# A change to a kernel

A Trainium2 kernel in raw Bass. Each change is traced through the code before it is run; then its result is given, and at the end why.

## The inputs

From the reference program:

~~~python
D_MODEL = 1024
BATCH = 1
SEQ = 512
DEPTH = 2
HEAD_DIM = 64
GM_GROUPS = 4
GM_CHUNK = 128
GM_WIDTH = GM_GROUPS * HEAD_DIM
DA_HEADS = 4
DA_QK_DIM = HEAD_DIM // 2
DA_V_DIM = HEAD_DIM
DA_QK_WIDTH = DA_HEADS * 2 * DA_QK_DIM
DA_WIDTH = DA_HEADS * DA_V_DIM
NSA_HEADS = 8
NSA_KV_GROUPS = 2
NSA_WIDTH = NSA_HEADS * HEAD_DIM
NSA_KV_WIDTH = NSA_KV_GROUPS * HEAD_DIM
CMP_LEN = 32
CMP_STRIDE = 16
CMP_HIDDEN = 256
SLC_LEN = 64
SLC_TOPK = 16
WIN = 512
FORCE_BONUS = 1000.0
Q_BLOCK = 128
SLC_Q_BLOCK = 64
D_FF = 2816
ROPE_THETA = 10000.0
EPS = 1e-6
N_MOD = 9
D_MIX = GM_WIDTH + DA_WIDTH + NSA_WIDTH
IN_WIDTHS = (GM_WIDTH, GM_WIDTH,
             DA_QK_WIDTH, DA_QK_WIDTH, DA_WIDTH,
             NSA_WIDTH, NSA_KV_WIDTH, NSA_KV_WIDTH, NSA_KV_WIDTH,
             NSA_KV_WIDTH, NSA_KV_WIDTH, NSA_KV_WIDTH, 3 * NSA_HEADS)
D_IN = 2 * GM_WIDTH + 2 * DA_QK_WIDTH + DA_WIDTH + NSA_WIDTH + 6 * NSA_KV_WIDTH + 3 * NSA_HEADS
DEPTH_2 = 1
D_MIX_2 = D_MODEL
def setup_inputs(seed=0):
    out = dict(first_inputs(seed))
    for name, value in second_inputs(seed + 1).items():
        if name != "x":
            out[name + "_2"] = value
    return out
def setup_inputs(seed=0):
    import zlib
    import numpy as np
    out = dict(_drawn_inputs(seed))
    spreads = {}
    factors = {'gm_ln_g': 5.217, 'da_lambda': 8.0, 'da_sub_g': 4.984, 'nsa_cmp_pe': 28.253}
    for name, (base, spread) in spreads.items():
        noise = np.random.default_rng([zlib.crc32(name.encode()), seed]).standard_normal(out[name].shape)
        drawn = base * np.exp(spread * noise) if base else spread * noise
        out[name] = __import__('jax').numpy.asarray(drawn.astype(out[name].dtype))
    for name, factor in factors.items():
        out[name] = (out[name] * factor).astype(out[name].dtype)
    return out
~~~

## The kernel

This version passes the check below. Parts that the changes do not touch are left out, as marked.

~~~python
import math
from contextlib import ExitStack
import numpy as np
import concourse.bass as bass
from concourse import mybir
F32 = mybir.dt.float32
U32 = mybir.dt.uint32
F32R = mybir.dt.float32r
BF16 = mybir.dt.bfloat16
ALU = mybir.AluOpType
ACT = mybir.ActivationFunctionType
X = mybir.AxisListType.X
P = 128
D = 1024
S = 512
L = 2
KD = D // P
TT = S // P
FF = 2816
KF = FF // P
HD = 64
# ... lines 22 to 27 left out
TOP = 16
PH = 8
NSEL = PH * TOP
C_IDENT, C_ONES, C_BLK, C_MASK, C_ROTD, C_ROTN = 0, 128, 256, 384, 512, 640
# ... lines 32 to 35 left out
P_BADA, P_NG, P_LNG, P_BS, P_SUBG, P_LAMV, P_PE, P_ALL = 0, 72, 96, 352, 608, 609, 737, 784
Q_CAW, Q_CAB, Q_NG, Q_NB, Q_PSC, Q_CCW, Q_L1G, Q_L1B, Q_FG, Q_ALL = 0, 62, 64, 66, 68, 70, 76, 84, 92, 112
GU, DQ, DK, NQ, KC, VC, KS, KW, NZ = 0, 2, 4, 6, 10, 12, 14, 15, 16
# ... lines 39 to 61 left out
def semaphores(nc, ctx, names, stage):
    sems = {}
    for n in names.split():
        n, _, many = n.partition("*")
        own = [ctx.enter_context(nc.semaphore(f"{stage}_{n}{k}" if many else f"{stage}_{n}")) for k in range(int(many or 1))]
        sems[n] = own if many else own[0]
    return sems
def zero(sp, sems):
    for own in sems.values():
        for s in own if isinstance(own, list) else [own]:
            sp.sem_clear(s)
class Handover:
    def __init__(self):
        self.before, self.now = None, None
    def take(self, nc, stage, names):
        ctx = ExitStack()
        self.now = (ctx, semaphores(nc, ctx, names, stage))
        return self.now[1]
    def zero_before(self, sp):
        if self.before is not None:
            zero(sp, self.before[1])
    def leave(self):
        if self.before is not None:
            self.before[0].close()
        self.before = self.now
def modulate(nc, T, link, n):
    c = slice(24 * n, 24 * n + 16)
    link(nc.vector.tensor_tensor(T.mod[:, c], T.raw[:, c], T.par[:, P_BADA + 24 * n:P_BADA + 24 * n + 16], ALU.add))
    link(nc.vector.scalar_tensor_tensor(T.gain[:, 8 * n:8 * n + 8], T.mod[:, 24 * n + 8:24 * n + 16], 1.0,
                                        T.par[:, P_NG + 8 * n:P_NG + 8 * n + 8], ALU.add, ALU.mult))
def modulate_gate(nc, T, link, n):
    c = slice(24 * n + 16, 24 * n + 24)
    link(nc.vector.tensor_tensor(T.mod[:, c], T.raw[:, c], T.par[:, P_BADA + 24 * n + 16:P_BADA + 24 * n + 24], ALU.add))
    if n != 1:
        link(nc.vector.tensor_scalar(T.mod[:, c], T.mod[:, c], 0.5, None, ALU.mult))
# ... lines 97 to 145 stand in the diff
            sp.dma_start(T.par[:, P_LNG:], T.d["par"][0][:, P_LNG:]).then_inc(M["lc_rest"], 16)
            sp.dma_start(T.q1[:, :], T.d["q1"]).then_inc(M["lc_rest"], 16)
            for n in (4, 5):
                sp.wait_ge(M["w_in"][n], 16)
            sp.wait_ge(M["lc_rest"], 32)
        @block.scalar
        def _(act):
            act.wait_ge(M["lc_col"], 16)
# ... lines 154 to 217 stand in the diff
                for j in range(TRIO):
                    nc.tensor.matmul(ps[:, j], T.whi[:, j, w], hh[:, k], start=k == 0, stop=False)
                    nc.tensor.matmul(ps[:, j], T.wlo[:, j, w], hh[:, k], start=False, stop=False)
# ... lines 221 to 241 stand in the diff
            link.add(nc.vector.memset(T.eps[:, 0:1], EPS))
            link.add(nc.vector.memset(T.eps[:, 1:2], LN_EPS))
# ... lines 244 to 282 stand in the diff
class Stream:
    def __init__(self, nc, T, M, first):
        self.nc, self.T, self.M, self.first = nc, T, M, first
    def ahead(self, sp=None, act=None, pool=None, pe=None):
        if sp is not None:
            for j in range(2):
                sp.sem_inc(self.M["w_in"][j], 32)
        if act is not None:
            act.sem_inc(self.M["w_hi"], 3)
        if pool is not None:
            pool.sem_inc(self.M["w_lo"], 5)
        if pe is not None:
            pe.sem_inc(self.M["w_mm"], 4)
    def load(self, sp, i, j):
        sp.wait_ge(self.M["w_lo"], i * 4 + j + 1)
        sp.dma_start(self.T.wraw[:, j % 2], self.T.d["wts"][self.first + i * 4 + j]).then_inc(self.M["w_in"][j % 2], 16)
    def landed(self, sp, n):
        sp.wait_ge(self.M["w_in"][n % 2], 16 * (n // 2) + 16)
    def round(self, act, i, j):
        act.wait_ge(self.M["w_in"][j % 2], i * 32 + 16 * (j // 2) + 16)
        act.wait_ge(self.M["w_mm"], i * 4 + j + 1)
        self.nc.scalar.activation(self.T.whi[:, j % 4], self.T.wraw[:, j % 2], ACT.Copy).then_inc(self.M["w_hi"], 1)
    def rest(self, pool, i, j):
        pool.wait_ge(self.M["w_hi"], i * 4 + j + 1)
        self.nc.gpsimd.tensor_tensor(self.T.wlo[:, j % 4], self.T.wraw[:, j % 2], self.T.whi[:, j % 4].bitcast(F32),
                                     ALU.subtract).then_inc(self.M["w_lo"], 1)
# ... lines 309 to 314 left out
    def slices(self, pe, i, j, out, xh, xl, k0, kt, first, last, x_split):
        pe.wait_ge(self.M["w_lo"], i * 4 + j + 3)
# ... lines 317 to 324 left out
    def pair(self, pe, out, xh, xl, x_hi, x_lo, n=0, done=0, order=range(KD)):
        pe.wait_ge(self.M["w_lo"], n + 4)
        for at, k in enumerate(order):
# ... lines 328 to 338 left out
def keep_busy(nc, T, pe, out, n, width=S):
    for _ in range(n):
        nc.tensor.matmul(out[:, 0:width], T.const[:, C_IDENT:C_IDENT + P], T.const[:, 0:width], start=True, stop=True,
                         skip_group_check=True)
HALVES = (slice(0, S // 2), slice(S // 2, S))
class Sums:
    def __init__(self, nc, T, M, acc, sq, ps):
        self.nc, self.T, self.M, self.acc, self.sq, self.ps = nc, T, M, acc, sq, ps
    def square(self, act, o, done):
        act.wait_ge(done, o + 1)
        if o >= 3:
            act.wait_ge(self.M["n_acc"], o - 2)
        out = self.acc if o == 0 else self.sq[:, o % 2]
        if o < KD - 1:
            self.nc.scalar.activation(out, self.T.xT[:, o], ACT.Square).then_inc(self.M["n_sq"], 1)
            return
        for a, t in enumerate(HALVES):
            act.wait_ge(done, o + 1 + a)
            self.nc.scalar.activation(out[:, t], self.T.xT[:, o, t], ACT.Square).then_inc(self.M["n_sq"], 1)
# ... lines 358 to 362 left out
    def total(self, pe, spare):
        pe.wait_ge(self.M["n_acc"], KD - 2)
        token_sums(self.nc, self.T, self.ps, self.acc, True, False)
        for a in range(2):
            pe.wait_ge(self.M["n_sq"], KD + a)
            mm = token_sums(self.nc, self.T, self.ps, self.sq[:, (KD - 1) % 2], False, a == 1, range(2 * a, 2 * a + 2))
        mm.then_inc(self.M["n_sum"], 1)
    def root(self, act):
        act.wait_ge(self.M["n_sum"], 1)
        self.nc.scalar.activation(self.T.root[:, :], self.ps[:, 0:TT], ACT.Sqrt, bias=self.T.eps[:, 0:1]).then_inc(self.M["n_root"], 1)
    def rstd(self, dve):
        dve.wait_ge(self.M["n_root"], 1)
        widen(self.nc, self.T, dve, self.M["n_rstd"])
    def spread(self, pe):
        spread(self.nc, self.T, pe, self.M["n_rstd"], self.T.psN)
def token_sums(nc, T, out, x, first, last, tiles=range(TT)):
    for t in tiles:
        mm = nc.tensor.matmul(out[:, t:t + 1], x[:, t * P:(t + 1) * P], T.const[:, C_ONES:C_ONES + 1],
                              start=first and t == 0, stop=last and t == TT - 1, skip_group_check=True)
    return mm
def widen(nc, T, dve, sem):
    nc.vector.reciprocal(T.inv[:, :], T.root[:, :]).then_inc(sem, 1)
    dve.wait_ge(sem, 1)
    wide = T.wide[:, :].rearrange("p (t m) -> p t m", t=TT)
    for a in range(2):
        nc.vector.tensor_copy(wide[:, 2 * a:2 * a + 2], T.inv[:, 2 * a:2 * a + 2].unsqueeze(2).to_broadcast([P, 2, P])
                              ).then_inc(sem, 1)
def spread(nc, T, pe, sem, out):
    for t in range(TT):
        pe.wait_ge(sem, t // 2 + 2)
        mm = nc.tensor.matmul(out[:, t * P:(t + 1) * P], T.wide[:, t * P:(t + 1) * P], T.const[:, C_IDENT:C_IDENT + P],
                              start=True, stop=True, skip_group_check=True)
    return mm
N_SEMS = "n_u n_hi n_lo "
def norm_split(nc, T, M, u, hi, lo, gain, shift, act=None, dve=None):
    slots = u.shape[1]
    for k in range(KD + 1):
        if act is not None and k < KD:
            act.wait_ge(M["n_u"], k + 1)
            nc.scalar.activation(hi[:, k], u[:, k % slots], ACT.Identity, bias=shift[:, k:k + 1]).then_inc(M["n_hi"], 1)
        if dve is not None:
            if k < KD:
                if slots == 2 and k >= 2:
                    dve.wait_ge(M["n_lo"], k - 1)
                nc.vector.scalar_tensor_tensor(u[:, k % slots], T.xT[:, k], gain[:, k:k + 1], T.psN[:, :],
                                               ALU.mult, ALU.mult).then_inc(M["n_u"], 1)
            if k:
                dve.wait_ge(M["n_hi"], k)
                nc.vector.scalar_tensor_tensor(lo[:, k - 1], u[:, (k - 1) % slots], shift[:, k - 1:k],
                                               hi[:, k - 1].bitcast(F32), ALU.add,
                                               ALU.subtract).then_inc(M["n_lo"], 1)
def split(nc, M, x, hi, lo, dve):
    for k in range(KD):
        dve.wait_ge(M["x_hi"], k + 1)
        nc.vector.tensor_tensor(lo[:, k], x[:, k], hi[:, k].bitcast(F32), ALU.subtract).then_inc(M["x_lo"], 1)
# ... lines 418 to 421 left out
def ffn(nc, T, layer, which):
    begun = layer == 0 and which == 0
    m = 2 * which
    shift, gain = T.mod[:, 24 * m:24 * m + 8], T.gain[:, 8 * m:8 * m + 8]
# ... lines 426 to 428 left out
    EARLY = 0 if which else 7
    ahead = which and layer + 1 < L
    col0, dots = (0, 16 * ahead) if which else (16 + 4 * EARLY, 56 - 4 * EARLY)
    mod_layer = layer + which
    split = ((3, 3, 3, 3, 2, 2, 0, 0) if ahead else (0,) * KD) if which else (4, 4, 4, 4, 4, 4, 4, 0)
    KL = 16
    with ExitStack() as ctx:
        sb = lambda n, s, t=F32: ctx.enter_context(nc.sbuf_tensor(n + T.tag + str(which), s, t))
        with ExitStack() as c2:
            wrow0 = c2.enter_context(nc.sbuf_tensor("m0_wrow" + T.tag + str(which), [P, 16, D], F32))
        ah = sb("f_ah", [P, KL, S], F32R)
        al = sb("f_al", [P, KL, S], F32R)
        with ExitStack() as c2:
            ahe = c2.enter_context(nc.sbuf_tensor("f_ahe" + T.tag + str(which), [P, KF - KL, S], F32R))
            ale = c2.enter_context(nc.sbuf_tensor("f_ale" + T.tag + str(which), [P, KF - KL, S], F32R))
        with ExitStack() as c2:
            erow = c2.enter_context(nc.sbuf_tensor("m_erow" + T.tag + str(which), [P, 2, 2, D], F32))
# ... lines 446 to 452 stand in the diff
        a32 = sb("f_a32", [P, 2, S])
        lt = sb("f_lt", [P, 16])
        some = sb("m_some", [P, 48])
        with ExitStack() as c2:
            hh = c2.enter_context(nc.sbuf_tensor("f_hh" + T.tag + str(which), [P, KD, S], F32R))
            hl = c2.enter_context(nc.sbuf_tensor("f_hl" + T.tag + str(which), [P, KD, S], F32R))
        wrow = sb("m_wrow", [P, 3, 2, D])
        prod = sb("m_prod", [P, D])
# ... lines 461 to 467 stand in the diff
        norm = (nc, T, M, sg, hh, hl, gain, shift)
        with nc.Block() as block:
            @block.sync
            def _(sp):
                T.sems.zero_before(sp)
                W.ahead(sp=sp)
                if begun:
                    for j in range(2):
                        sp.sem_inc(M["w_in"][j], 16)
                if EARLY:
                    def early(i, tiles):
                        for j in tiles:
                            W.load(sp, i, j)
                        for g in range(2):
                            sp.wait_ge(M["m_dot"], i * 4 + 2 * g - 1)
                            sp.dma_start(erow[:, g], T.d["ada"][mod_layer, i * 2 + 8 + g]).then_inc(M["m_early"][g], 16)
                    for g in range(2):
                        sp.dma_start(erow[:, g], T.d["ada"][mod_layer, 8 + g]).then_inc(M["m_early"][g], 16)
# ... lines 486 to 492 left out
                if ahead:
                    sp.dma_start(T.par[:, :], T.d["par"][layer + 1]).then_inc(M["f_par"], 16)
# ... lines 495 to 497 left out
                for o in range(KD):
                    while rows < dots // 2 and 2 * rows < sum(split[:o + 1]):
                        if rows < 3:
                            sp.wait_ge(M["w_mm"], UP + 4)
                        else:
                            sp.wait_ge(M["m_dot"], 4 * EARLY + 2 * (rows - 3) + 3)
                        sp.dma_start(wrow[:, rows % 3], T.d["ada"][mod_layer, col0 // 2 + rows]
                                     ).then_inc(M["m_row"][rows % 3], 16)
# ... lines 506 to 512 left out
            def _(pool):
                W.ahead(pool=pool)
                if begun:
                    pool.sem_inc(M["w_lo"], 1)
# ... lines 517 to 528 left out
            def _(act):
                W.ahead(act=act)
                if begun:
                    act.sem_inc(M["w_hi"], 1)
                else:
                    norm_split(*norm, act=act)
                def silu(i, g):
                    act.wait_ge(M["w_mm"], i * 4 + 2 * g + 5)
                    act.wait_ge(M["f_prod"], i * 2 + g + 1)
                    nc.scalar.activation(sg[:, g], ps[:, 2 * g], ACT.Silu).then_inc(M["f_silu"], 1)
# ... lines 539 to 589 left out
                dve.sem_inc(M["m_dot"], 1)
# ... lines 591 to 657 left out
def proj_mix(nc, T, layer):
    with ExitStack() as ctx:
        M = T.sems.take(nc, "proj_mix", N_SEMS + S_SEMS + "p_rope p_wt p_hi p_lo p_tmm p_tout z_act z_dve "
                                "r_w r_rot r_t1 r_rope r_ch r_var r_root r_tri r_vn r_gelu r_sq r_sg r_y r_sig "
                                "c_w1 c_pe c_zero c_mm1 c_silu c_turn c_hid c_mm2 c_k c_rot")
        sb = lambda n, s, t=F32: ctx.enter_context(nc.sbuf_tensor(n + T.tag, s, t))
        hh = sb("p_hh", [P, KD, S], F32R)
        hl = sb("p_hl", [P, KD, S], F32R)
# ... lines 666 to 686 left out
        psG = ctx.enter_context(nc.psum_tensor("c_psG" + T.tag, [P, S], F32))
        psK = T.psN[:, :].rearrange("p (n c) -> p n c", n=4)
        hidden, turned = psG[:, 0:256], psG[:, 256:512].rearrange("p (a k n) -> p a k n", a=2, k=2)
        act_rows = T.z[:, VC, 256:512]
        chunks = ((0, 512), (512, NTOK - 512))
        shift = T.mod[:, 24:32]
# ... lines 693 to 699 left out
        with nc.Block() as block:
# ... lines 701 to 721 left out
            def _(pool):
                W.ahead(pool=pool)
                def blocks(kv):
                    made = 8 * kv
                    for g in range(2):
                        pool.wait_ge(M["z_dve"], 2 * kv + g + 1)
                        src = T.z[:, (KC, VC)[kv] + g, :].rearrange("p (c l two) -> p l c two", two=2, l=8)
# ... lines 729 to 756 left out
            def _(act):
# ... lines 758 to 771 left out
                for s in range(ROPE0 + 1, PROJ_T + 1):
                    z = Z_ORDER[s - 1]
                    act.wait_ge(M["w_mm"], s + 4)
                    if z >= DQ:
                        scale = 32 ** -0.5 if DQ <= z < DK else 64 ** -0.5 if NQ <= z < NQ + 4 else 1.0
# ... lines 777 to 979 left out
def soft_attention(nc, T):
# ... lines 981 to 985 left out
    SLOTS, LAG = 4, 3
# ... lines 987 to 1000 left out
    with ExitStack() as ctx:
        M = T.sems.take(nc, "soft_attention", "a_s a_nm a_e a_rc a_pr a_ch a_t a_te a_td a_pv a_o "
                                "a_cs a_cm a_ce a_cp a_ct a_cte a_gate b_sq b_sum b_mean b_root b_wide b_mm b_y")
# ... lines 1004 to 1013 left out
        sq = sb("a_sq", [P, 2, S])
        root = sb("a_root", [P, 16])
        rstd = sb("a_rstd", [P, 16])
# ... lines 1017 to 1019 left out
        wide = sb("a_wide", [P, 16, HD])
# ... lines 1021 to 1027 left out
        with nc.Block() as block:
# ... lines 1029 to 1032 left out
            def _(pe):
# ... lines 1034 to 1062 left out
                def values(v):
# ... lines 1064 to 1071 left out
                    for k in range(i + 1):
                        for b in range(1 if da else 2):
                            for r in range(2):
                                c = TD + t * P + 64 * r if da else (TVS, TVW)[b] + 64 * r
                                prob = PT[:, v % 2, r, 0, k] if da else PT[:, v % 2, b, r, k]
                                mm = nc.tensor.matmul(psO[64 * r:64 * r + 64, i * P:(i + 1) * P],
# ... lines 1078 to 1080 left out
                                                      skip_group_check=True)
                    if not da and closes:
                        pe.wait_ge(M["a_cte"], t + 1)
                        mm = nc.tensor.matmul(psO[:, :], T.vcmp[:, :], ctp[:, :], start=False, stop=True,
                                              skip_group_check=True)
# ... lines 1086 to 1209 left out
                def weights(g):
                    da, t, i, s = place(g)
                    q = g % SLOTS
                    dve.wait_ge(M["a_e"], 2 * g + 2)
                    if da:
                        n = P * (i + 1)
                        first = 8 * t + 2 * i + s
                        link(nc.vector.reciprocal(rc[:, q, 1:2], sm[:, q, 1:2]))
                        link(nc.vector.tensor_scalar(rc[:, q, 1:2], rc[:, q, 1:2], nlam[:, 0:1],
                                                     den[:, first:first + 1], ALU.mult, ALU.mult))
                        nc.vector.scalar_tensor_tensor(pb[:, q, 0, 0:n], pb[:, q, 1, 0:n], rc[:, q, 1:2],
                                                       pb[:, q, 0, 0:n], ALU.mult, ALU.add).then_inc(M["a_pr"], 1)
                    else:
                        nc.vector.reciprocal(rc[:, q], sm[:, q]).then_inc(M["a_rc"], 1)
# ... lines 1224 to 1302 left out
        M = T.sems.take(nc, "out_proj", S_SEMS + Q_SEMS + "x_hi x_lo o_res o_pre")
# ... lines 1304 to 1306 left out
        sq = ctx.enter_context(nc.sbuf_tensor("o_sq" + T.tag, [P, 2, S], F32))
        pre = ctx.enter_context(nc.sbuf_tensor("o_pre" + T.tag, [P, 16], F32))
        W = Stream(nc, T, M, at)
        ps = ctx.enter_context(nc.psum_tensor("o_ps" + T.tag, [P, 4, S], F32))
# ... lines 1311 to 1369 left out
def second_mix(nc, T):
# ... lines 1371 to 1373 left out
    PADA, PADP, PADC = 32, 16, 2
# ... lines 1375 to 1377 left out
    scale = HD ** -0.5
# ... lines 1379 to 1389 left out
        M = T.sems.take(nc, "second_mix", S_SEMS + "x_f x_hi x_lo p_wt v_tmm z_act z_dve "
                                "v_w v_pad v_diag v_ch v_conv v_dmm v_dc v_win v_pool v_mu v_cen v_sq v_var v_root v_rcp "
                                "v_nrm v_sc v_y k_c k_s k_sig k_scan k_w k_t k_te k_pv k_o "
                                "o_first o_piv o_low o_res n_acc n_sqa l_part l_mu l_msb l_cen l_cp l_sq l_sum l_var l_pre l_root n_rstd")
# ... lines 1394 to 1400 left out
        sg = sb("m_sg", [P, 2, S])
        chs = sb("m_chs", [P, 2, S])
        stay = sb("k_stay", [P, 2, sum(widths)])
        take = sb("k_take", [P, 2, sum(widths)])
# ... lines 1405 to 1412 left out
        first = sb("v_first", [P, 2, 16])
# ... lines 1414 to 1419 left out
        psD = T.psN
# ... lines 1421 to 1431 left out
        def bank(name):
            return psZ[:, uses.index(name) % 2]
# ... lines 1434 to 1466 left out
                def turn(un):
                    hd, t, r, i, cols = place(un)
                    pe.wait_ge(M["k_w"], un + 1)
                    if un >= 2:
                        pe.wait_ge(M["k_te"], un - 1)
                    for k in range(i + 1):
                        mm = nc.tensor.transpose(psT[:, un % 2, k * P:(k + 1) * P],
                                                 take[:, hd % 2, starts[i] + k * P:starts[i] + (k + 1) * P], ident)
                    mm.then_inc(M["k_t"], 1)
# ... lines 1476 to 1603 left out
                def high(k):
                    nc.scalar.activation(xh[:, k], y[:, k], ACT.Copy).then_inc(M["x_hi"], 1)
# ... lines 1606 to 1714 left out
                def low(k, n):
                    dve.wait_ge(M["x_hi"], KD + n + 1)
                    nc.vector.tensor_tensor(xl[:, k], y[:, k], xh[:, k].bitcast(F32), ALU.subtract).then_inc(M["x_lo"], 1)
# ... lines 1718 to 1862 left out
def flat(tile, row, size, at=0):
    whole = tile[:, :, :].rearrange("p m k -> p (m k)")
    at = row * tile.shape[-1] + at
# ... lines 1866 to 1955 left out
        src = self.T.d["wts"][self.first + n].rearrange("p (a b) -> p a b", a=self.raw(n).shape[1])
# ... lines 1957 to 1970 left out
    def rest(self, pool, n):
        pool.wait_ge(self.M["w_hi"], n + 1)
        hi = self.T.whi[:, self.at(n)].rearrange("p (a b) -> p a b", a=self.raw(n).shape[1])
        lo = self.T.wlo[:, self.at(n)].rearrange("p (a b) -> p a b", a=self.raw(n).shape[1])
        self.nc.gpsimd.tensor_tensor(lo, self.raw(n), hi.bitcast(F32), ALU.subtract).then_inc(self.M["w_lo"], 1)
# ... lines 1976 to 1982 left out
def peer(nc, T):
# ... lines 1984 to 1999 left out
    with ExitStack() as ctx:
        M = T.sems.take(nc, "peer", S_SEMS + f"w_ahead*5 x_t x_n x_hi x_lo e_keys e_q e_q0 e_s0 e_s1 e_sc e_sv e_top e_ch e_x e_xo x_c x_cp g_uv*{LOW + TOPS + OWN + SPARE} "
                                "g_dot g_gelu g_w g_diag g_mm g_ln g_wide g_lnp g_al g_ch g_st g_cp g_rt g_fin g_out g_end h_dif h_exp h_pick h_some")
# ... lines 2003 to 2005 left out
        dot, wgt, diag, aid = T.dot, T.wgt, T.diag, T.aid
        rest, st, mv = T.rest, T.st, T.mv
# ... lines 2008 to 2017 left out
        EARLY = len(early)
# ... lines 2019 to 2036 left out
        with nc.Block() as block:
# ... lines 2038 to 2089 left out
            def _(pe):
# ... lines 2091 to 2106 left out
                def turn(n):
                    t, half = divmod(n, 2)
                    pe.wait_ge(M["x_n"], 4 * half + 4)
                    if n >= 2:
                        pe.wait_ge(M["e_xo"], n - 1)
                    for k in range(4):
                        mm = nc.tensor.transpose(psX[:, half, k * P:(k + 1) * P],
                                                 T.xT[:, 4 * half + k, t * P:(t + 1) * P], ident)
                    mm.then_inc(M["e_x"], 1)
# ... lines 2116 to 2119 left out
                def widen(a):
                    pe.wait_ge(M["g_ln"], 16)
                    pe.wait_ge(M["e_q"], NQ2)
                    if a:
                        pe.wait_ge(M["e_sv"], NQ2)
                        pe.wait_ge(M["e_top"], NQ2)
                    for k in range(4):
                        one = T.const[0:8, C_IDENT + 4 * a + k:C_IDENT + 4 * a + k + 1].to_broadcast([8, P])
                        mm = nc.tensor.matmul((psQ, psS)[a][:, k // 2, k % 2 * 256:k % 2 * 256 + 256], one, lnrow, start=True,
                                              stop=True)
                    mm.then_inc(M["g_wide"], 1)
# ... lines 2131 to 2177 left out
                def group(t, n):
                    for k in range(TOP):
                        j = LOOP0 * TOP + k
                        pe.wait_ge(M["g_uv"][slot_of[j]], n * 16 + 16 * (turn_of[j] + 1 - LOOP0))
                        pe.wait_ge(M["g_diag"], n * TOP + k + 1)
                        for c in range(2):
                            mm = nc.tensor.matmul(banks[t % 2][c], diag[:, (LOOPS + k // FOUR) % 4, k % FOUR],
                                                  slots[slot_of[j]][:, D + c * S:D + (c + 1) * S], start=False,
                                                  stop=k == TOP - 1, skip_group_check=True)
                        mm.then_inc(M["g_mm"], 1)
# ... lines 2188 to 2200 left out
            def _(act):
# ... lines 2202 to 2213 left out
                def turned(n):
# ... lines 2215 to 2220 left out
                def weights(s):
                    j0, size = sets[s]
                    act.wait_ge(M["g_dot"], j0 + size)
                    nc.scalar.activation(dot[:, s % 4, 0:size], dot[:, s % 4, 0:size],
                                         ACT.Gelu_apprx_tanh).then_inc(M["g_gelu"], 1)
                    act.wait_ge(M["g_gelu"], s + 1)
                    act.wait_ge(M["h_pick"], j0 // TOP + 1)
                    for k in range(size):
                        at = j0 % TOP + k
                        nc.scalar.activation(wgt[:, s % 4, k:k + 1], dot[:, s % 4, k:k + 1], ACT.Copy,
                                             scale=T.gates[:, j0 // TOP, at:at + 1]).then_inc(M["g_w"], 1)
                    act.wait_ge(M["g_w"], j0 + size)
                    if s >= 4:
                        act.wait_ge(M["g_mm"], sum(sets[s - 4]))
                    for k in range(size):
                        nc.scalar.activation(diag[:, s % 4, k], ident, ACT.Copy,
                                             scale=wgt[:, s % 4, k:k + 1]).then_inc(M["g_diag"], 1)
                for k in range(KD):
                    act.wait_ge(M["x_t"], k + 1)
                    nc.scalar.activation(T.xT[:, k], tmp[:, k % 2], ACT.Identity,
                                         scale=T.q1[:, Q_L1G + k:Q_L1G + k + 1],
                                         bias=T.q1[:, Q_L1B + k:Q_L1B + k + 1]).then_inc(M["x_n"], 1)
# ... lines 2243 to 2310 left out
            def _(dve):
# ... lines 2312 to 2332 left out
                def kept(u):
                    src, tv, ti = rest[:, 1], B["best"], B["pos"]
# ... lines 2335 to 2342 left out
                def dots(s):
                    j0, size = sets[s]
                    if j0 == 0:
                        dve.wait_ge(M["e_xo"], 2)
                    if j0 == PH * TOP:
                        dve.wait_ge(M["e_xo"], 2 * TT)
                    if s >= 4:
                        dve.wait_ge(M["g_w"], sum(sets[s - 4]))
                    for k in range(size):
                        j = j0 + k
                        u = slots[slot_of[j]][:, 0:D]
                        landed(dve, j)
                        nc.vector.tensor_tensor_reduce(u, u, xtok[:, j // (PH * TOP)], 1.0, 0.0, ALU.mult, ALU.add,
                                                       dot[:, s % 4, k:k + 1]).then_inc(M["g_dot"], 1)
# ... lines 2357 to 2458 left out
                def group(n, t, keeps=True, picks=True):
                    if picks:
                        half(n + 2, "best")
                        half(n + 2, "pick")
                    for q in range(TOP // FOUR):
                        four(n, q, t)
                        if q < 2 and keeps:
                            kept(2 * n - 2 * LOOP0 + q)
# ... lines 2467 to 2483 left out
def build(nc, d):
    T = Tensors()
    T.d = d
    T.sems = Handover()
    with ExitStack() as ctx:
        sb = lambda n, s: ctx.enter_context(nc.sbuf_tensor(n, s, F32))
        T.const = sb("const", [P, C_ALL])
        T.xT = sb("xT", [P, KD, S])
        T.q1 = sb("q1", [P, Q_ALL])
        T.eps = sb("eps", [P, 16])
        T.zero = sb("zero", [P, P])
        with ExitStack() as cw:
# ... lines 2496 to 2498 left out
            T.rstd = cw.enter_context(nc.sbuf_tensor("rstd", [P, S], F32))
            T.wide = T.rstd
            T.root, T.inv = T.eps[:, 4:8], T.eps[:, 8:12]
            T.psN = ctx.enter_context(nc.psum_tensor("psN", [P, S], F32))
# ... lines 2503 to 2537 left out
        T.low = sb("g_low", [P, 5, 2 * D])
        sb("g_hold", [P, 2 * S + TT * D + 4096 + SLOTS_OWN * 2 * D + 2048 + 2048 + 1024 + 3072 + 256 + 128 + small])
        T.top = sb("g_top", [P, 4, 2 * D])
# ... lines 2541 to 2544 left out
        T.crow = s1("crow", [P, D])
        T.par = s1("par", [P, P_ALL])
        T.mod = s1("mod", [P, 80])
        T.gain = s1("gain", [P, 32])
        T.raw = s1("raw", [P, 112])
        T.lam = s1("lam", [P, 16])
        T.ccol = s1("ccol", [P, 64])[:, 0:KD]
# ... lines 2552 to 2571 left out
def constants():
# ... lines 2573 to 2581 left out
    for at, cos, sin, half in ((C_ROTD, C_COSD, C_SIND, 16), (C_ROTN, C_COSN, C_SINN, 32)):
# ... lines 2583 to 2586 left out
        low = p % (2 * half) < half
# ... lines 2588 to 2601 left out
            win = np.where(p < 64, (2, 8)[a], (4, 16)[a])
            c[:, C_INVC + 16 * a + t] = 1.0 / np.minimum(t + 1, win)
    c[:, C_IOTA:C_IOTA + 16] = np.arange(16)[None]
    c[:, C_SCALE:C_SCALE + NZ] = 1.0
    c[:, C_SCALE + DQ:C_SCALE + DQ + 2] = 32 ** -0.5
    c[:, C_SCALE + NQ:C_SCALE + NQ + 4] = 64 ** -0.5
    return c, rope
def tiles(w, cols):
    k, n = w.shape[0] // P, len(cols) // P
    return w[:, cols].reshape(k, P, n, P).transpose(2, 1, 0, 3).reshape(n, P, k * P)
def columns(v):
    return v.reshape(-1, P).T
def layouts(i):
    a = {}
    c = np.ascontiguousarray
    a["const"], a["rope"] = constants()
    a["xT"] = c(i["x"][0].T.reshape(KD, P, S).transpose(1, 0, 2))
# ... lines 2619 to 2625 stand in the diff
        for n in range(3):
            par[l, :, P_NG + 8 * n:P_NG + 8 * n + 8] = columns(i["norm_g"][l, n])
        par[l, :, P_LNG:P_LNG + 256] = i["gm_ln_g"][l][None]
        par[l, :, P_BS:P_BS + 256] = np.repeat(i["gm_b_s"][l].reshape(2, 2, P), 64, axis=1).transpose(1, 0, 2).reshape(P, 256)
        par[l, :, P_SUBG] = np.tile(i["da_sub_g"][l], 2)
        par[l, :, P_LAMV:P_LAMV + 128] = i["da_lambda"][l].reshape(1, 128)
        par[l, :, P_PE:P_PE + 32] = i["nsa_cmp_pe"][l].reshape(2, 16, 2, HD).transpose(2, 3, 0, 1).reshape(P, 32)
    a["par"] = par
    r = np.arange
    o = 1280
    q = [np.concatenate([r(o + 64 * t, o + 64 * t + 64), r(o + 64 * (t + 4), o + 64 * (t + 4) + 64)]) for t in range(4)]
    dup = lambda s: np.concatenate([r(s, s + 64)] * 2 + [r(s + 64, s + 128)] * 2)
    zc = np.concatenate([r(0, 256), r(512, 768), r(768, 1024)] + q + [dup(1792), dup(1920), r(2048, 2176), r(2304, 2432)])
    tc = np.concatenate([r(256, 512), r(1024, 1280), r(2176, 2304), r(2432, 2560), r(2560, 2584)])
    a["wtok"] = c(i["w_in"][:, :, tc].reshape(L, KD, P, NTOK).transpose(0, 2, 1, 3))
    a["ws"] = c(i["gm_w_s"].transpose(0, 3, 1, 2))
    a["w1"] = c(i["nsa_cmp_w1"].reshape(L, 32, P, 256).transpose(0, 2, 1, 3))
# ... lines 2643 to 2656 left out
                stream.append(tiles(i["w_in"][l], zc)[list(Z_ORDER)])
# ... lines 2658 to 2671 left out
    for at, n in ((Q_CAB, "conv_a_b_2"), (Q_NG, "norm_a_g_2"), (Q_NB, "norm_a_b_2"), (Q_PSC, "pool_scale_2"),
                  (Q_L1G, "ln1_g_2"), (Q_L1B, "ln1_b_2")):
# ... lines 2674 to 2695 left out
~~~

## The check

Each version is built for the chip and then run in the instruction-level simulator with its race detector on. The run must end, and the outputs must be finite and agree with the reference within bounds. A version can fail by a data race, a semaphore race, a deadlock, NaN or inf, wrong values, a read of memory that it has not written, or a refusal by the build. The simulator fills memory that was never written with NaN and refuses most reads of bytes that still belong to an earlier tile.

## Change 1, to the kernel above

~~~diff
--- before.py
+++ after.py
@@ -97,49 +97,51 @@
 def mod_dot(nc, T, dve, M, row, prod, out, d):
     dve.wait_ge(M["m_dot"], d + 1)
     nc.vector.tensor_tensor_reduce(prod, row, T.crow[:, :], 1.0, 0.0, ALU.mult, ALU.add, out).then_inc(M["m_dot"], 1)
-ON_PE = 6
 TRIO = 3
-def first_products(nc, T, wrow, own, hh, hl, u, prod, ps, psD):
-    third, fourth, sq, xr = own
-    SLOTS = xr.shape[1]
-    M = T.sems.take(nc, "first", "lc_c lc_col lc_silu lc_const lc_x*2 lc_par lc_rest m_row*16 m_dot m_ch m_pre m_pd m_sg m_bg "
-                            "n_sq n_sum n_root n_rstd n_xr n_v n_hi n_lo w_in*6 w_hi w_lo")
+GROUP = 4
+def first_products(nc, T, wrow, own, hh, hl, u, prod, ps, psD, psE):
+    third, fourth, sq, line = own
+    M = T.sems.take(nc, "first", "lc_c lc_col lc_silu lc_const lc_x*2 lc_par lc_rest m_wide*8 m_row*8 m_dot m_ch m_bg m_line m_flat "
+                            "m_turn m_shift n_sq n_sum n_root n_rstd n_u n_hi n_lo w_in*6 w_hi w_lo")
     raws = [T.wraw[:, 0], T.wraw[:, 1], third[:, :], fourth[:, :]]
     shift, gain, above = T.mod[:, 0:8], T.gain[:, 0:8], T.mod[:, 8:16]
-    scale_at = lambda k: KD + k
-    bank = lambda b: (psD[:, 0], psD[:, 1], ps[:, TRIO])[b % 3]
-    dot_order = [scale_at(0), scale_at(1), 6, 7] + [scale_at(k) for k in range(2, KD)]
+    wide = [wrow[:, 4 * g:4 * g + 4].rearrange("p a d -> p (a d)").rearrange("p (c n) -> p c n", c=KD) for g in range(2)]
+    turned = (ps[:, TRIO], psE[:, :])
+    root = T.rstd
     with nc.Block() as block:
         @block.sync
         def _(sp):
-            def row(b):
-                src = T.d["adap"][b] if b < ON_PE else T.d["ada"][0, b // 2][:, b % 2]
-                sp.dma_start(wrow[:, b], src).then_inc(M["m_row"][b], 16)
+            def group(g, q):
+                sp.dma_start(wide[g][:, 2 * q:2 * q + 2], T.d["adaw"][g, :, 2 * q:2 * q + 2]).then_inc(M["m_wide"][4 * g + q], 16)
+            def row(k):
+                sp.dma_start(wrow[:, 8 + k], T.d["ada"][0, 4 + k // 2][:, k % 2]).then_inc(M["m_row"][k], 16)
             def weights(n):
                 sp.dma_start(raws[n], T.d["wts"][n]).then_inc(M["w_in"][n], 16)
             def x(a):
                 sp.dma_start(T.xT[:, 4 * a:4 * a + 4], T.d["xT"][:, 4 * a:4 * a + 4]).then_inc(M["lc_x"][a], 16)
             sp.dma_start(T.ccol[:, :], T.d["ccol"]).then_inc(M["lc_col"], 16)
+            for q in range(2):
+                group(0, q)
             sp.dma_start(T.crow[:, :], T.d["c"]).then_inc(M["lc_c"], 16)
-            row(scale_at(0))
-            row(scale_at(1))
+            sp.dma_start(T.const[:, :], T.d["const"]).then_inc(M["lc_const"], 16)
             x(0)
+            for q in range(2, 4):
+                group(0, q)
+            row(0)
+            x(1)
+            sp.dma_start(T.par[:, 0:P_LNG], T.d["par"][0][:, 0:P_LNG]).then_inc(M["lc_par"], 16)
+            row(1)
+            for n in range(TRIO):
+                weights(n)
+            row(2)
+            row(3)
+            for q in range(4):
+                group(1, q)
+            row(4)
+            row(5)
+            weights(3)
             row(6)
-            sp.dma_start(T.const[:, :], T.d["const"]).then_inc(M["lc_const"], 16)
-            sp.dma_start(T.par[:, 0:P_LNG], T.d["par"][0][:, 0:P_LNG]).then_inc(M["lc_par"], 16)
-            x(1)
-            row(0)
-            weights(0)
             row(7)
-            weights(1)
-            row(1)
-            weights(2)
-            for k in range(2, KD):
-                row(scale_at(k))
-                if k < ON_PE:
-                    row(k)
-                if k == 4:
-                    weights(3)
             for n in (4, 5):
                 sp.wait_ge(M["w_lo"], n - 3)
                 sp.dma_start(T.wraw[:, n - 4], T.d["wts"][n]).then_inc(M["w_in"][n], 16)
@@ -154,64 +156,63 @@
             nc.scalar.activation(T.ccol[:, :], T.ccol[:, :], ACT.Silu).then_inc(M["lc_silu"], 1)
             act.wait_ge(M["lc_c"], 16)
             nc.scalar.activation(T.crow[:, :], T.crow[:, :], ACT.Silu).then_inc(M["lc_silu"], 1)
-            act.wait_ge(M["m_ch"], 3)
-            nc.scalar.activation(T.eps[:, 12:13], T.eps[:, 0:1], ACT.Sqrt).then_inc(M["m_pre"], 1)
-            for k in range(KD):
+            def square(k):
                 act.wait_ge(M["lc_x"][k // 4], 16)
                 if k >= 2:
                     act.wait_ge(M["n_sum"], k - 1)
                 nc.scalar.activation(sq[:, k % 2], T.xT[:, k], ACT.Square).then_inc(M["n_sq"], 1)
-            act.wait_ge(M["n_sum"], KD)
-            nc.scalar.activation(T.root[:, :], T.psN[:, 0:TT], ACT.Sqrt, bias=T.eps[:, 0:1]).then_inc(M["n_root"], 1)
+            def flat_line(g):
+                act.wait_ge(M["m_line"], g + 1)
+                nc.scalar.activation(line[0:1, g], psD[0:1, g], ACT.Copy).then_inc(M["m_flat"], 1)
             def round_weights(n):
                 act.wait_ge(M["w_in"][n], 16)
                 nc.scalar.activation(T.whi[:, n], raws[n], ACT.Copy).then_inc(M["w_hi"], 1)
+            def high(k):
+                act.wait_ge(M["m_shift"], k // GROUP + 1)
+                act.wait_ge(M["n_u"], k + 1)
+                nc.scalar.activation(hh[:, k], u[:, k % 2], ACT.Identity, bias=shift[:, k:k + 1]).then_inc(M["n_hi"], 1)
+            for k in range(4):
+                square(k)
+            flat_line(0)
+            for k in range(4, KD):
+                square(k)
+            act.wait_ge(M["n_sum"], KD)
+            act.wait_ge(M["m_ch"], 3)
+            nc.scalar.activation(root[:, :], T.psN[:, :], ACT.Sqrt, bias=T.eps[:, 0:1]).then_inc(M["n_root"], 1)
             for n in range(TRIO):
                 round_weights(n)
-            act.wait_ge(M["lc_par"], 16)
-            act.wait_ge(M["m_bg"], 1)
-            for k in range(KD):
-                if k == 5:
-                    round_weights(3)
-                if k < ON_PE:
-                    act.wait_ge(M["m_pd"], k + 1)
-                    found = bank(k)[:, k:k + 1]
-                else:
-                    act.wait_ge(M["m_dot"], dot_order.index(k) + 2)
-                    found = T.raw[:, k:k + 1]
-                nc.scalar.activation(shift[:, k:k + 1], found, ACT.Identity,
-                                     bias=T.par[:, P_BADA + k:P_BADA + k + 1]).then_inc(M["m_sg"], 1)
-                at = scale_at(k)
-                act.wait_ge(M["m_dot"], dot_order.index(at) + 2)
-                nc.scalar.activation(gain[:, k:k + 1], T.raw[:, at:at + 1], ACT.Identity,
-                                     scale=T.par[:, P_NG + k:P_NG + k + 1], bias=above[:, k:k + 1]).then_inc(M["m_sg"], 1)
-                act.wait_ge(M["m_sg"], 2 * k + 2)
-                act.wait_ge(M["n_xr"], k + 1)
-                nc.scalar.activation(hh[:, k], xr[:, k % SLOTS], ACT.Identity, scale=gain[:, k:k + 1],
-                                     bias=shift[:, k:k + 1]).then_inc(M["n_hi"], 1)
+            for k in range(3):
+                high(k)
+            flat_line(1)
+            high(3)
+            high(4)
+            high(5)
+            round_weights(3)
+            high(6)
+            high(7)
         @block.gpsimd
         def _(pool):
-            def rest(n):
+            for n in range(TRIO + 1):
                 pool.wait_ge(M["w_hi"], n + 1)
                 nc.gpsimd.tensor_tensor(T.wlo[:, n], raws[n], T.whi[:, n].bitcast(F32), ALU.subtract).then_inc(M["w_lo"], 1)
-            for n in range(TRIO):
-                rest(n)
-            for k in range(KD):
-                pool.wait_ge(M["n_hi"], k + 1)
-                pool.wait_ge(M["n_v"], k + 1)
-                nc.gpsimd.tensor_tensor(hl[:, k], u[:, k % 2], hh[:, k].bitcast(F32), ALU.subtract).then_inc(M["n_lo"], 1)
-                if k == 5:
-                    rest(3)
         @block.tensor
         def _(pe):
-            def found(b):
-                pe.wait_ge(M["m_row"][b], 16)
-                if b >= 3:
-                    pe.wait_ge(M["m_sg"], 2 * (b - 3) + 1)
-                for c in range(KD):
-                    mm = nc.tensor.matmul(bank(b)[:, b:b + 1], wrow[:, b, c * P:(c + 1) * P], T.ccol[:, c:c + 1],
-                                          start=c == 0, stop=c == KD - 1, skip_group_check=True)
-                mm.then_inc(M["m_pd"], 1)
+            def dots(g, q):
+                pe.wait_ge(M["m_wide"][4 * g + q], 16)
+                for c in (2 * q, 2 * q + 1):
+                    mm = nc.tensor.matmul(psD[0:1, g], T.ccol[:, c:c + 1], wide[g][:, c], start=c == 0, stop=c == KD - 1)
+                if q == 3:
+                    mm.then_inc(M["m_line"], 1)
+            def turn(g):
+                pe.wait_ge(M["m_flat"], g + 1)
+                for k in range(GROUP):
+                    mm = nc.tensor.matmul(turned[g][:, k:k + 1], line[0:1, g, k * P:(k + 1) * P], T.const[0:1, C_IDENT:C_IDENT + 1],
+                                          start=True, stop=True, skip_group_check=True)
+                mm.then_inc(M["m_turn"], 1)
+            def total(k):
+                pe.wait_ge(M["n_sq"], k + 1)
+                nc.tensor.matmul(T.psN[:, :], T.const[:, C_ONES:C_ONES + P], sq[:, k % 2], start=k == 0,
+                                 stop=k == KD - 1).then_inc(M["n_sum"], 1)
             def trio(k):
                 w = slice(k * P, (k + 1) * P)
                 pe.wait_ge(M["n_hi"], k + 1)
@@ -221,21 +222,29 @@
                 pe.wait_ge(M["n_lo"], k + 1)
                 for j in range(TRIO):
                     nc.tensor.matmul(ps[:, j], T.whi[:, j, w], hl[:, k], start=False, stop=k == KD - 1)
+            pe.wait_ge(M["lc_silu"], 1)
+            for q in range(2):
+                dots(0, q)
             pe.wait_ge(M["lc_const"], 16)
-            keep_busy(nc, T, pe, psD[:, 1], 4)
-            for k in range(KD):
-                pe.wait_ge(M["n_sq"], k + 1)
-                token_sums(nc, T, T.psN, sq[:, k % 2], k == 0, k == KD - 1).then_inc(M["n_sum"], 1)
-                keep_busy(nc, T, pe, psD[:, 1], 1, 256)
-            pe.wait_ge(M["lc_silu"], 1)
-            found(0)
-            spread(nc, T, pe, M["n_rstd"], T.psN).then_inc(M["n_rstd"], 1)
-            found(1)
+            for k in range(4):
+                total(k)
+            for q in range(2, 4):
+                dots(0, q)
+            keep_busy(nc, T, pe, psE, 2)
+            turn(0)
+            keep_busy(nc, T, pe, psE, 2)
+            for k in range(4, KD):
+                total(k)
+            keep_busy(nc, T, pe, psE, 8)
             pe.wait_ge(M["w_lo"], TRIO)
             for k in range(KD):
-                if k + 2 < ON_PE:
-                    found(k + 2)
-                trio(k)
+                if k < 4:
+                    trio(k)
+                    dots(1, k)
+                else:
+                    if k == 4:
+                        turn(1)
+                    trio(k)
         @block.vector
         def _(dve):
             link = Chain(dve, M["m_ch"])
@@ -244,39 +253,46 @@
             link(nc.vector.memset(T.zero[:, :], 0.0))
             dve.wait_ge(M["lc_silu"], 2)
             dve.sem_inc(M["m_dot"], 1)
-            def dot(d):
-                b = dot_order[d]
-                dve.wait_ge(M["m_row"][b], 16)
-                mod_dot(nc, T, dve, M, wrow[:, b], prod, T.raw[:, b:b + 1], d)
+            def dot(k):
+                dve.wait_ge(M["m_row"][k], 16)
+                mod_dot(nc, T, dve, M, wrow[:, 8 + k], prod, T.raw[:, KD + k:KD + k + 1], k)
+            def moved(g):
+                c = slice(GROUP * g, GROUP * g + GROUP)
+                dve.wait_ge(M["m_turn"], g + 1)
+                nc.vector.tensor_tensor(shift[:, c], turned[g][:, 0:GROUP], T.par[:, P_BADA + GROUP * g:P_BADA + GROUP * g + GROUP],
+                                        ALU.add).then_inc(M["m_shift"], 1)
             def scaled(k):
-                if k >= SLOTS:
-                    dve.wait_ge(M["n_hi"], k - SLOTS + 1)
-                    dve.wait_ge(M["n_v"], k - SLOTS + 1)
-                nc.vector.tensor_tensor(xr[:, k % SLOTS], T.xT[:, k], T.psN[:, :], ALU.mult).then_inc(M["n_xr"], 1)
-            def moved(k):
-                dve.wait_ge(M["m_sg"], 2 * k + 2)
-                dve.wait_ge(M["n_xr"], k + 1)
+                dve.wait_ge(M["m_dot"], k + 2)
+                link(nc.vector.scalar_tensor_tensor(gain[:, k:k + 1], T.raw[:, KD + k:KD + k + 1], T.par[:, P_NG + k:P_NG + k + 1],
+                                                    above[:, k:k + 1], ALU.mult, ALU.add))
                 if k >= 2:
                     dve.wait_ge(M["n_lo"], k - 1)
-                nc.vector.tensor_scalar(u[:, k % 2], xr[:, k % SLOTS], gain[:, k:k + 1], shift[:, k:k + 1], ALU.mult,
-                                        ALU.add).then_inc(M["n_v"], 1)
-            for d in range(3):
-                dot(d)
+                nc.vector.scalar_tensor_tensor(u[:, k % 2], T.xT[:, k], gain[:, k:k + 1], root[:, :], ALU.mult,
+                                               ALU.mult).then_inc(M["n_u"], 1)
+            def low(k):
+                dve.wait_ge(M["n_hi"], k + 1)
+                nc.vector.scalar_tensor_tensor(hl[:, k], u[:, k % 2], shift[:, k:k + 1], hh[:, k].bitcast(F32), ALU.add,
+                                               ALU.subtract).then_inc(M["n_lo"], 1)
+            dot(0)
             dve.wait_ge(M["lc_par"], 16)
             nc.vector.scalar_tensor_tensor(above, T.par[:, P_BADA + 8:P_BADA + 16], 1.0, T.par[:, P_NG:P_NG + 8], ALU.add,
                                            ALU.mult).then_inc(M["m_bg"], 1)
+            dve.wait_ge(M["m_bg"], 1)
+            moved(0)
+            dot(1)
             dve.wait_ge(M["n_root"], 1)
-            widen(nc, T, dve, M["n_rstd"])
-            dot(3)
-            dve.wait_ge(M["n_rstd"], 4)
-            for k in range(2):
+            nc.vector.reciprocal(root[:, :], root[:, :]).then_inc(M["n_rstd"], 1)
+            dve.wait_ge(M["n_rstd"], 1)
+            scaled(0)
+            scaled(1)
+            low(0)
+            for k in range(2, KD):
+                dot(k)
+                if k == 4:
+                    moved(1)
                 scaled(k)
-            for k in range(2, KD):
-                moved(k - 2)
-                scaled(k)
-                dot(k + 2)
-            moved(KD - 2)
-            moved(KD - 1)
+                low(k - 1)
+            low(KD - 1)
     T.sems.leave()
 S_SEMS = "w_in*2 w_hi w_lo w_mm "
 Q_SEMS = "n_sq n_acc n_sum n_root n_rstd "
@@ -446,7 +462,9 @@
             eprod = c2.enter_context(nc.sbuf_tensor("m_eprod" + T.tag + str(which), [P, D], F32))
         with ExitStack() as c2:
             own = [c2.enter_context(nc.sbuf_tensor("m0_" + n + T.tag + str(which), s, F32))
-                   for n, s in (("third", [P, D]), ("fourth", [P, D]), ("sq", [P, 2, S]), ("xr", [P, 6, S]))]
+                   for n, s in (("third", [P, D]), ("fourth", [P, D]), ("sq", [P, 2, S]), ("line", [P, 2, S]))]
+        with ExitStack() as c2:
+            psE = c2.enter_context(nc.psum_tensor("m0_psE" + T.tag + str(which), [P, S], F32))
         c3 = ctx.enter_context(ExitStack())
         c3.enter_context(nc.sbuf_tensor("f_hold" + T.tag + str(which), [P, 2 * (KF - KL), S], F32R))
         sg = sb("f_sg", [P, 2, S])
@@ -461,7 +479,7 @@
         ps = ctx.enter_context(nc.psum_tensor("f_ps" + T.tag + str(which), [P, 4, S], F32))
         psD = ctx.enter_context(nc.psum_tensor("f_psD" + T.tag + str(which), [P, 2, S], F32))
         if begun:
-            first_products(nc, T, wrow0, own, hh, hl, sg, a32[:, :, :].rearrange("p a t -> p (a t)"), ps, psD)
+            first_products(nc, T, wrow0, own, hh, hl, sg, a32[:, :, :].rearrange("p a t -> p (a t)"), ps, psD, psE)
         M = T.sems.take(nc, f"ffn{which}", FFN_SEMS)
         W = Stream(nc, T, M, layer * LAYER_T + (FFN_T + PROJ_T + OUT_T if which else 0))
         Q = Sums(nc, T, M, a32[:, 0], sg, T.psN)
@@ -2619,7 +2637,7 @@
     a["c"] = c(np.broadcast_to(i["c"], (P, D)))
     a["ada"] = c(i["w_ada"].transpose(0, 2, 1).reshape(L, 36, 2, P, D).transpose(0, 1, 3, 2, 4))
     a["ccol"] = c(columns(i["c"]))
-    a["adap"] = c(i["w_ada"][0][:, 0:ON_PE * P].reshape(KD, P, ON_PE, P).transpose(2, 1, 0, 3).reshape(ON_PE, P, D))
+    a["adaw"] = c(i["w_ada"][0][:, 0:D].reshape(KD, P, 2, S).transpose(2, 1, 0, 3))
     par = np.zeros((L, P, P_ALL), np.float32)
     for l in range(L):
         par[l, :, P_BADA:P_BADA + 72] = columns(i["b_ada"][l])
~~~

### Trace

1. Hunks in order.
 - `first_products` signature and semaphores: `psE` is added, `xr` becomes `line`; `m_wide*8`, `m_row*8`, `m_line`, `m_flat`, `m_turn`, `m_shift` and `n_u` appear; `m_pd`, `m_sg`, `n_xr`, `n_v` and `m_pre` go.
 - Sync queue: eight `adaw` pieces go into `wide[g]` (rows 0 to 7 of `wrow`) and eight scale rows into rows 8 to 15.
 - ScalarE: `square`, `flat_line`, a full-width Sqrt into `root = T.rstd`, and `high`.
 - GpSimd: only the weight remainders stay.
 - TensorE: `dots` into `psD[0:1, g]`, `turn` into `turned[g]`, `total` into `psN`, and a new main loop.
 - VectorE: `moved(g)`, `scaled(k)`, `low(k)`.
 - `ffn`: `own` gets `line`; `psE` is opened in a `c2` that closes before `ps` and `psD` are allocated.
 - `layouts`: `adap` becomes `adaw`.

2. Layout and loads. `adaw` is `[0:D].reshape(KD, P, 2, S).transpose(2, 1, 0, 3)`, shape (2, 128, 8, 512). `group(g, q)` moves [128, 2, 512] into `wide[g][:, 2q:2q+2]`, and `wide[g]` is 4 × 1024 = 8 × 512 columns. Shapes agree. `row(k)` reads `ada[0, 4 + k // 2][:, k % 2]`, which is old index 8 + k, the scale rows. Each piece and each row has its own semaphore, so there is one DMA per count. The SBUF scratch shrinks: `line` is 2 × 512 where `xr` was 6 × 512.

3. Operands of the new matmuls. `dots` has stationary `ccol[:, c:c+1]` (128 × 1) and moving 128 × 512, out 1 × 512 in one bank. `turn` has stationary `line[0:1, g, 128 columns]` and moving `const[0:1, C_IDENT:C_IDENT+1]`, which is 1.0, out [128, 1]. Both fit the bank limit, and both read SBUF and write PSUM. `line` is written by `flat_line` before `turn`, through `m_flat`. No fault here.

4. First half of the schedule. TensorE: `dots(0, 0)`, `dots(0, 1)`, `total(0..3)`, `dots(0, 2)`, `dots(0, 3)`. `m_line` reaches 1. ScalarE: squares 0 to 3; square 3 needs `n_sum` 2, given by `total(1)`; then `flat_line(0)` waits `m_line` 1 and raises `m_flat` to 1. `turn(0)` proceeds and gives `m_turn` 1. Squares 4 to 7 and totals 4 to 7 follow, and `n_sum` reaches 8. The Sqrt waits `m_ch` 3, which the earlier memsets supply. This half drains.

5. VectorE start. `sem_inc(M["m_dot"], 1)` makes it 1; `dot(0)` makes it 2; `moved(0)` waits `m_turn` 1 and gives `m_shift` 1; `dot(1)` makes it 3. The reciprocal in place on `root` is followed by a wait on `n_rstd` 1. `scaled(0)` waits `m_dot` 2. `scaled(1)` waits 3. `low(0)` waits `n_hi` 1. Does overwriting `u[:, k % 2]` at k=2 race with `high(0)`? `scaled(2)` waits `n_lo` 1, and `low(0)` itself waited for `n_hi` 1, so both readers of slot 0 are done.

6. ScalarE's main part, by hand. After the three `round_weights` the order is `high(0)`, `high(1)`, `high(2)`, `flat_line(1)`, `high(3)`. Each `high(k)` adds one to `n_hi`, so `n_hi` is 3 when `flat_line(1)` is reached. `flat_line(1)` begins with `act.wait_ge(M["m_line"], g + 1)`, that is `m_line` 2.

7. Who gives `m_line` 2? Only `dots(1, 3)`, by `if q == 3: mm.then_inc(M["m_line"], 1)`. TensorE's loop for k < 4 runs `trio(k)` and then `dots(1, k)`. By hand: `trio(0)`, `dots(1, 0)`, `trio(1)`, `dots(1, 1)`, `trio(2)`, `dots(1, 2)`, `trio(3)`, `dots(1, 3)`.
 `trio(3)` opens with `pe.wait_ge(M["n_hi"], k + 1)`, that is `n_hi` 4.

8. Does anything else raise `n_hi` to 4? Its increments in this block are all in `high`, and the fourth is `high(3)`, which stands behind `flat_line(1)` on ScalarE. So ScalarE waits at `m_line` 2 for `dots(1, 3)`; that stands behind `trio(3)` on TensorE; `trio(3)` waits for `high(3)`; and that stands behind ScalarE's wait. A wait stalls its own engine's stream, so nothing after it can run first. The Trainium skill on TensorE lets only LDWEIGHTS be pulled ahead; matmuls start and complete in program order. The cycle is closed.

9. Could the semaphores have been advanced from elsewhere? No `sem_inc` on `n_hi` or `m_line` stands in the block; the only one is on `m_dot`. `T.sems.take` gives this stage its own semaphores.

10. VectorE has a second cycle. For k=2 it runs `low(1)`, for k=3 `low(2)`, and at k=4 `moved(1)` before `low(3)`. `moved(1)` waits `m_turn` 2, from `turn(1)`, which TensorE reaches after `trio(3)`. `trio(3)` also has `pe.wait_ge(M["n_lo"], k + 1)`, that is 4, which is `low(3)`. So even with `flat_line(1)` moved, VectorE and TensorE would wait on each other.

11. The `psE` allocation. It is released before `ps` is allocated, and the other scratch tensors in `ffn` show this pattern gives their bytes to later tensors. If PSUM follows, `psE` lies on `ps[:, 0]`, and `turn(1)` with `start=True` would land in an open `trio` accumulation and clear its written-bits. The placement itself is not printed. It would act only at `turn(1)`, which is not reached. The earlier `keep_busy` writes to `psE` come before `trio(0)` on the same engine, whose k=0 matmuls have `start=True`.

12. Races before the stall. `psD[:, 1]` is read by ScalarE only after `m_line` 2; `ps[:, TRIO]` is read by `moved(0)` after `m_turn` 1 and not rewritten here; `psN` is read after `n_sum` 8; `shift[:, 0:4]` is read by ScalarE after `m_shift` 1. None is open.

13. Weighing. The ScalarE and TensorE cycle is in program order and in exact counts (`n_hi` stuck at 3, `m_line` stuck at 1), so it holds on every schedule; the VectorE cycle agrees with it. The possible overlap of `psE` with `ps` would be another fault, but it lies behind the stall. The forecast is that the first stage never ends.

Verdict before the run: it deadlocks (chance of passing: 2 in 100).

### Result

The version deadlocked.

~~~text
DeadlockException: Deadlock detected!
simulate(): machine quiescent with 46 timeline(s) still parked — deadlock:
  core 0 I-136: parked on SemWait { wait: SyncWait { sync_type: semaphore, id: 127, ant_name: Some("first_m_line"), wait_mode: sem_ge_imm, wait_value: Some(2), wait_reg: None }, receive_overhead_ns: 8 }
  core 0 I-163: parked on SemWait { wait: SyncWait { sync_type: semaphore, id: 144, ant_name: Some("first_w_hi"), wait_mode: sem_ge_imm, wait_value: Some(4), wait_reg: None }, receive_overhead_ns: 35 }
  core 0 I-257: parked on SemWait { wait: SyncWait { sync_type: semaphore, id: 136, ant_name: Some("first_n_hi"), wait_mode: sem_ge_imm, wait_value: Some(4), wait_reg: None }, receive_overhead_ns: 29 }
~~~

## Trying a fix

Steps 6 to 8 found it: `first_m_line` 2 (I-136) is `flat_line(1)`, and `first_n_hi` 4 (I-257) fits `trio(3)`. `first_w_hi` 4 (I-163) is GpSimd behind `round_weights(3)`. Steps 10 and 11 name two more faults, `moved(1)` and the likely `psE` overlap; three of 46 timelines are printed.

~~~diff
--- before.py
+++ after.py
@@ -107,5 +107,5 @@
     shift, gain, above = T.mod[:, 0:8], T.gain[:, 0:8], T.mod[:, 8:16]
     wide = [wrow[:, 4 * g:4 * g + 4].rearrange("p a d -> p (a d)").rearrange("p (c n) -> p c n", c=KD) for g in range(2)]
-    turned = (ps[:, TRIO], psE[:, :])
+    turned = (ps[:, TRIO], ps[:, TRIO, GROUP:2 * GROUP])
     root = T.rstd
     with nc.Block() as block:
@@ -240,10 +240,8 @@
             for k in range(KD):
                 if k < 4:
-                    trio(k)
                     dots(1, k)
-                else:
-                    if k == 4:
-                        turn(1)
-                    trio(k)
+                if k == 3:
+                    turn(1)
+                trio(k)
         @block.vector
         def _(dve):
~~~

With `dots(1, 3)` and `turn(1)` ahead of `trio(3)`, `flat_line(1)` needs only `n_hi` 3 and `n_lo` 3, which are reached, and `moved(1)` no longer waits for `low(3)`. The second turn uses unused columns of `ps[:, TRIO]`, whose earlier reader is ordered by `m_shift` and `n_hi`. The early `keep_busy` writes likely fall on `ps[:, 0]`, which `trio(0)` restarts. Left-out readers of `T.raw` and the values remain the risk. Chance of passing: 82 in 100.

The patched version passed the check.

The run confirms that the patched order ends with values in bounds; it was not run on a chip. The patch cures the fault and keeps both grouped products. In it `trio(3)` stands behind `turn(1)`, so behind ScalarE's `flat_line(1)`; with VectorE's order unchanged this is needed, since `low(3)` stands behind `moved(1)`. The move off `psE` was not tested alone: the overlap with `ps` that it guards against is inferred, not proven. The `keep_busy` writes to `psE` remain.

## Why change 1 failed

The deciding rule comes from the code: a count whose only producer stands behind its waiter, directly or through the waits of other engines, never arrives. Each engine issues in program order, so a group's last product has to be issued ahead of any wait whose count is raised only behind a wait for that product.

The earlier passing kernel issued `found(k + 2)` ahead of `trio(k)`. The product for a shift k below `ON_PE` therefore stood behind no trio past k - 3, and ScalarE waited for it only after issuing `hh[:, k - 1]`.

A chip would hang too (not run); the Trainium skill on debugging hangs names unsatisfiable semaphore waits as a cause.

The trace in hindsight. The forecast before the first run was right, and steps 6 to 8 decided it. Step 10's VectorE cycle follows from the code; no printed message line shows it, and the patched version removes both cycles by one reordering on TensorE. Step 4 leaned on the left-out `Chain` for `m_ch`; the stall at `m_line` 2, later on ScalarE, settles that. Step 11's doubt about `psE` stays unsettled: the failing version never reached `turn(1)`, and the patched version no longer turns into `psE`, though its early `keep_busy` writes there remain.

To carry over. When work is split into groups whose later group is produced inside a loop that consumes the earlier one, list each engine's waits around the boundary trip, and check on every engine separately that nothing the later group's producer needs stands behind a wait for that group.
